# A change to a kernel

A Trainium2 kernel in raw Bass. Each change is traced through the code before it is run; then its result is given, and at the end why.

## The inputs

From the reference program:

~~~python
D_MODEL = 1024
BATCH = 1
SEQ = 256
DEPTH = 2
ATTN_WIDTH = D_MODEL // 2
HEAD_DIM = 64
N_ATTN_HEADS = ATTN_WIDTH // HEAD_DIM
DILATED_PATTERNS = ((128, 1), (512, 4), (2048, 16))
REL_BUCKETS = 32
REL_MAX_DISTANCE = 1024
SSM_WIDTH = D_MODEL - ATTN_WIDTH
SSM_GROUP = 16
SSM_GROUPS = SSM_WIDTH // SSM_GROUP
SSM_STATE = 64
STEP_MIN = 1e-3
STEP_MAX = 1e-1
PEER_HEADS = 8
PEER_KEYS = 128
PEER_EXPERTS = PEER_KEYS * PEER_KEYS
PEER_QUERY_DIM = 128
PEER_TOPK = 16
PEER_CHUNK = 128
EPS = 1e-6
NEG_INF = -1e30
kernel_name = "hybrid_dilated_attn_s5_peer_encoder"
_drawn_inputs = setup_inputs
def setup_inputs(seed: int = 0) -> dict:
    key = jax.random.key(seed)
    ks = jax.random.split(key, 24)
    f32 = jnp.float32
    def nrm(k, shape, scale):
        return jax.random.normal(k, shape, f32) * scale
    mix_in = 3 * ATTN_WIDTH + SSM_WIDTH
    ssm_shape = (DEPTH, 2, SSM_GROUPS, SSM_STATE)
    return {
        "x": nrm(ks[0], (BATCH, SEQ, D_MODEL), 1.0),
        "w_in": nrm(ks[1], (DEPTH, D_MODEL, mix_in), D_MODEL ** -0.5),
        "w_out": nrm(ks[2], (DEPTH, D_MODEL, D_MODEL), D_MODEL ** -0.5),
        "rel_bias": nrm(ks[3], (REL_BUCKETS, N_ATTN_HEADS), 0.5),
        "g_attn": 1.0 + nrm(ks[4], (DEPTH, ATTN_WIDTH), 0.05),
        "g_ssm": 1.0 + nrm(ks[5], (DEPTH, SSM_WIDTH), 0.05),
        "norm_mix": 1.0 + nrm(ks[6], (DEPTH, D_MODEL), 0.05),
        "norm_ffn": 1.0 + nrm(ks[7], (DEPTH, D_MODEL), 0.05),
        "lam_re": -0.5 + nrm(ks[8], ssm_shape, 0.01),
        "lam_im": math.pi * jnp.arange(SSM_STATE, dtype=f32) + nrm(ks[9], ssm_shape, 0.01),
        "log_step": jax.random.uniform(ks[10], (DEPTH, 2, SSM_GROUPS), f32,
                                       minval=math.log(STEP_MIN), maxval=math.log(STEP_MAX)),
        "b_re": nrm(ks[11], (DEPTH, 2, SSM_GROUPS, SSM_STATE, SSM_GROUP), (2 * SSM_GROUP) ** -0.5),
        "b_im": nrm(ks[12], (DEPTH, 2, SSM_GROUPS, SSM_STATE, SSM_GROUP), (2 * SSM_GROUP) ** -0.5),
        "c_re": nrm(ks[13], (DEPTH, 2, SSM_GROUPS, SSM_GROUP, SSM_STATE), (2 * SSM_STATE) ** -0.5),
        "c_im": nrm(ks[14], (DEPTH, 2, SSM_GROUPS, SSM_GROUP, SSM_STATE), (2 * SSM_STATE) ** -0.5),
        "d_skip": nrm(ks[15], (DEPTH, SSM_WIDTH), 1.0),
        "w_glu": nrm(ks[16], (DEPTH, SSM_WIDTH, 2 * SSM_WIDTH), SSM_WIDTH ** -0.5),
        "w_query": nrm(ks[17], (DEPTH, D_MODEL, PEER_HEADS * PEER_QUERY_DIM), D_MODEL ** -0.5),
        "sub_keys": nrm(ks[18], (DEPTH, 2, PEER_HEADS, PEER_KEYS, PEER_QUERY_DIM // 2),
                         (PEER_QUERY_DIM // 2) ** -0.5),
        "expert_u": nrm(ks[19], (DEPTH, PEER_EXPERTS, D_MODEL), D_MODEL ** -0.5),
        "expert_v": nrm(ks[20], (DEPTH, PEER_EXPERTS, D_MODEL), PEER_HEADS ** -0.5),
        "norm_final": 1.0 + nrm(ks[21], (D_MODEL,), 0.05),
    }
def setup_inputs(seed=0):
    import zlib
    import numpy as np
    out = dict(_drawn_inputs(seed))
    spreads = {}
    factors = {}
    for name, (base, spread) in spreads.items():
        noise = np.random.default_rng([zlib.crc32(name.encode()), seed]).standard_normal(out[name].shape)
        drawn = base * np.exp(spread * noise) if base else spread * noise
        out[name] = __import__('jax').numpy.asarray(drawn.astype(out[name].dtype))
    for name, factor in factors.items():
        out[name] = (out[name] * factor).astype(out[name].dtype)
    return out
~~~

## The kernel

This version passes the check below. Parts that the changes do not touch are left out, as marked.

~~~python
import concourse.bass as bass
from concourse import mybir
from contextlib import ExitStack
F32 = mybir.dt.float32
F32R = mybir.dt.float32r
U32 = mybir.dt.uint32
ALU = mybir.AluOpType
ACT = mybir.ActivationFunctionType
AX = mybir.AxisListType
P = 128
D = 1024
S = 256
DEPTH = 2
AW = 512
HD = 64
NH = 8
NQ = 4
DC = D // P
TT = S // P
NT = 8
PH = 8
PK = 128
TOPK = 16
EPS = 1e-6
ROUND = 12582912.0
GRID14 = 768.0
TWO_PI_A = 6.28125
TWO_PI_B = 0.0019353071795864769
INV_TWO_PI = 0.15915494309189535
TWO_PI_BELOW = 6.28318501
HALF_PI = 1.5707963267948966
LOWEST = -3.0e38
NCONST = 3 * P + 32
TOEP = 2 * S
EARLY = 32
HOT = 8
assert HOT * PK == D
def encoder(nc, x, w_in, w_out, w_glu, w_query, keys, expert_u, expert_v, rel_bias, gains,
            norm_final, ssm_par, ssm_b, ssm_c, consts, bucket_rows, out):
    ctx = ExitStack()
    with ctx:
        def sb(name, shape, dt=F32):
            return ctx.enter_context(nc.sbuf_tensor(name, shape, dt))
        def sem(name):
            return ctx.enter_context(nc.semaphore(name))
# ... lines 46 to 54 left out
        sel_T = sb("sel_T", [P, 3, S])
# ... lines 56 to 58 left out
        w_hl = [sb(f"w_hl{i}", [P, 2, S], F32R) for i in range(2)]
        u_raw = [sb(f"u_raw{i}", [P, DC, P]) for i in range(2)]
        v_raw_all = sb("v_raw", [P, 2 * D])
        v_raw = [v_raw_all[:, i * D:(i + 1) * D] for i in range(2)]
        u_all = v_raw_all[:, :].rearrange("p (q r t) -> p q r t", q=NQ, r=2)
        act_w = sb("act_w", [P, 2, S])
        hot1 = [v_raw[b][:, :].rearrange("p (j n) -> p j n", j=HOT) for b in range(2)]
        hot2 = [u_raw[b][:, :, :] for b in range(2)]
        arena = sb("arena", [P, PK * S])
        gates = arena[:, :].rearrange("p (c t) -> p c t", t=S)
        at = [0]
        def take(words):
            at[0] += words
            assert at[0] <= PK * S
            return arena[:, at[0] - words:at[0]]
        xs_f = take(TT * D)
        xs = xs_f.rearrange("p (a n) -> p a n", a=TT)
# ... lines 76 to 78 left out
        slots = take(4 * S)
        c_raw = slots[:, 0:NT * 2 * 32].rearrange("p (n r m) -> p n r m", n=NT, r=2)
        qT, kT = (slots[:, i * S:(i + 1) * S] for i in (2, 3))
        ssm = slots.rearrange("p (a n) -> p a n", a=TT)
        v_sb = take(TT * P).rearrange("p (a n) -> p a n", a=TT)
        attn = take(TT * AW).rearrange("p (a n) -> p a n", a=TT)
        assert at[0] >= EARLY * S
        hT_f = take(DC * S)
        hT = hT_f.rearrange("p (k t) -> p k t", k=DC)
        mixn = hT_f.rearrange("p (a n) -> p a n", a=TT)
        bias_f = take(NH * 3 * P)
        bias = bias_f.rearrange("p (h n) -> p h n", h=NH)
        big = at[0]
        tab = take(2 * NT * S).rearrange("p (s n t) -> p s n t", s=2, n=NT)
        turn_f = take(2 * 2 * S)
        turn = turn_f.rearrange("p (s r t) -> p s r t", s=2, r=2)
        turn2 = take(2 * 2 * S).rearrange("p (s r t) -> p s r t", s=2, r=2)
# ... lines 96 to 119 left out
        at[0] = big
        def again(words):
            return take(words)
# ... lines 123 to 134 left out
        pick = again(2 * TT * S).rearrange("p (b a i j) -> p b a i j", b=2, a=TT, i=TOPK)
        sel = again(3 * TT * PH * TOPK).rearrange("p (k a h j) -> p k a h j", k=3, a=TT, h=PH)
        gsum = again(TT * PH).rearrange("p (a h) -> p a h", a=TT)
        assert at[0] <= big + DC * D
        xb = xs
        gfin = arena[:, TT * D:TT * D + D]
        rel_sb = arena[0:33, 8192:8192 + NH]
        rows_sb = arena[0:33, 8704:8704 + TOEP]
        toep_sb = arena[0:NH, 9216:9216 + TOEP]
        ps = ctx.enter_context(nc.psum_tensor("ps", [P, 8, 512], F32))
        toep_d = nc.dram_tensor("toep_scratch", [NH, TOEP], F32, kind="Internal")
        x_d = nc.dram_tensor("x_scratch", [P, TT * D], F32, kind="Internal")
        s_const = sem("s_const")
        s_memset = sem("s_memset")
        s_xin = sem("s_xin")
# ... lines 150 to 152 left out
        s_toep_sb = sem("s_toep_sb")
        s_toep_d = sem("s_toep_d")
        s_gain = sem("s_gain")
        s_par = sem("s_par")
        s_bias = sem("s_bias")
# ... lines 158 to 161 left out
        s_tr = sem("s_tr")
        s_hT = sem("s_hT")
# ... lines 164 to 221 left out
        s_hot1 = sem("s_hot1")
        s_hot2 = sem("s_hot2")
        s_gated = sem("s_gated")
        s_hot_free = sem("s_hot_free")
        s_gmul = sem("s_gmul")
        s_gates = sem("s_gates")
# ... lines 228 to 241 left out
        block = ctx.enter_context(nc.Block())
        def col(ap, i, n=1):
            return ap[:, bass.ds(i, n)]
        def over(ap, n):
            return ap.unsqueeze(1).broadcast_to([ap.shape[0], n, ap.shape[1]])
        @block.sync
        def _(sp):
            sp.dma_start(cst[:, :], consts).then_inc(s_const, 16)
            sp.dma_start(xs, x.rearrange("(a p) n -> p a n", p=P)).then_inc(s_xin, 16)
            sp.wait_ge(s_relones, 1)
            sp.dma_start(rel_sb[0:32, :], rel_bias).then_inc(s_rel, 16)
            sp.dma_start(rows_sb, bucket_rows).then_inc(s_rel, 16)
            sp.wait_ge(s_toep_sb, 1)
            sp.dma_start(toep_d.ap(), toep_sb).then_inc(s_toep_d, 16)
            sp.wait_ge(s_toep_d, 16)
            overlap = bass.AP(toep_d, 0, [[1, P], [TOEP, NH], [1, 3 * P]])
            def load_u(l, c, s):
                sp.dma_start(u_raw[s][:, :, :], expert_u[bass.ds(l * PK + c, 1), :, :]
                             .rearrange("o p n -> (o p) n").rearrange("p (k n) -> p k n", k=DC)).then_inc(s_u_ld[s], 16)
            def load_v(l, c, s):
                sp.dma_start(v_raw[s][:, :], expert_v[bass.ds(l * PK + c, 1), :, :]
                             .rearrange("o p n -> (o p) n")).then_inc(s_v_ld[s], 16)
            with sp.Fori(0, DEPTH) as l:
                sp.wait_ge(s_layer, 1 + l)
                sp.dma_start(gain[:, :], gains[bass.ds(l, 1), :, :].rearrange("o p n -> (o p) n"))\
                    .then_inc(s_gain, 16)
                sp.dma_start(par, ssm_par[bass.ds(l, 1), :, :, :].rearrange("o p k n -> (o p) k n"))\
                    .then_inc(s_par, 16)
                sp.dma_start(bias, overlap).then_inc(s_bias, 16)
                for s in range(2):
                    load_u(l, s, s)
                def load_w(it, kind, n, signal):
                    sp.dma_start(w_slot[:, kind:kind + n, :, :],
                                 w_in[bass.ds(it, 1), :, kind * D:(kind + n) * D].rearrange("o p n -> (o p) n")
                                 .rearrange("p (m k n) -> p m k n", m=n, k=DC)).then_inc(signal, 16)
                def load_c(it):
                    sp.dma_start(c_raw, ssm_c[bass.ds(it, 1), :, :].rearrange("o p n -> (o p) n")
                                 .rearrange("p (n r m) -> p n r m", n=NT, r=2)).then_inc(s_c_ld, 16)
                def load_b(it, half):
                    sp.wait_ge(s_bu, NT * it + 4 + 4 * half)
                    n = NT * P
                    sp.dma_start(b_f[:, half * n:(half + 1) * n],
                                 ssm_b[bass.ds(it, 1), :, half * n:(half + 1) * n].rearrange("o p n -> (o p) n"))\
                        .then_inc(s_b_ld[half], 16)
                load_w(l * NQ, 3, 1, s_w_u)
                load_w(l * NQ, 0, 2, s_w_qk)
                load_w(l * NQ, 2, 1, s_w_v)
                load_c(l * NQ)
                with sp.Fori(0, NQ - 1) as q:
                    it = l * NQ + q
                    load_b(it, 0)
                    sp.wait_ge(s_proj, 3 * it + 4)
                    load_w(it + 1, 3, 1, s_w_u)
                    load_b(it, 1)
# ... lines 296 to 310 left out
                sp.wait_ge(s_x1, TT * (l + 1))
                sp.dma_start(x_d.ap(), xs_f).then_inc(s_spill, 16)
                def load_head(h, s):
                    ih = l * PH + h
                    sp.dma_start(wq_slot[:, s, :, :], w_query[bass.ds(ih, 1), :, :]
                                 .rearrange("o p n -> (o p) n").rearrange("p (k n) -> p k n", k=DC))\
                        .then_inc(s_wq[s], 16)
                    sp.dma_start(key_slot[:, s, :], keys[bass.ds(ih, 1), :, :]
                                 .rearrange("o p n -> (o p) n")).then_inc(s_wq[s], 16)
                def next_u(c, s):
                    sp.wait_ge(s_u_lo, l * PK + c - 1)
                    load_u(l, c, s)
                def next_v(c, s):
                    sp.wait_ge(s_v_lo, l * PK + c - 1)
                    load_v(l, c, s)
                for s in range(2):
                    load_head(s, s)
                with sp.Fori(0, PH // 2 - 1) as hp:
                    for s in range(2):
                        for j in range(4):
                            next_u(hp * 8 + s * 4 + j + 2, j % 2)
                        sp.wait_ge(s_sc, 1 + l * PH + hp * 2 + s + 1)
                        load_head(hp * 2 + s + 2, s)
                for j in range(8):
                    next_u(EARLY - 8 + j + 2, j % 2)
                sp.wait_ge(s_gates, 4 + (l + 1) * (S // 4))
                for s in range(2):
                    load_v(l, s, s)
                with sp.Fori(0, EARLY // 2) as i:
                    for s in range(2):
                        next_v(i * 2 + s + 2, s)
# ... lines 342 to 345 left out
                sp.wait_ge(s_wt, (l + 1) * PK)
                sp.dma_start(xs_f, x_d.ap()).then_inc(s_xback, 16)
            sp.wait_ge(s_layer, 1 + DEPTH)
            sp.dma_start(gfin, norm_final.partition_broadcast(P)).then_inc(s_gfin, 16)
# ... lines 350 to 353 left out
        def _(pe):
            pe.wait_ge(s_const, 16)
            pe.wait_ge(s_rel, 32)
            pe.matmul(ps[0:NH, 0, :], rel_sb, rows_sb, start=True, stop=True).then_inc(s_toep_mm, 1)
            def transposes(src, a, sem_done):
                for c in range(DC):
                    m = pe.transpose(ps[:, 2 * a + c // 4, (c % 4) * P:(c % 4 + 1) * P],
                                     src[:, a, c * P:(c + 1) * P], ident)
                    if c % 4 == 3:
                        m.then_inc(sem_done, 1)
            with pe.Fori(0, DEPTH) as l:
                pe.wait_ge(s_toep_sb, 1)
                for a in range(TT):
                    pe.wait_ge(s_xn, 4 * l + a + 1)
# ... lines 368 to 391 left out
                def b_product(q, n):
                    it = l * NQ + q
                    if n % 4 == 0:
                        pe.wait_ge(s_b_ld[n // 4 % 2], 16 * (it + n // NT + 1))
                    if n % NT == 0:
                        pe.wait_ge(s_u_sb, it + n // NT + 1)
                    pe.wait_ge(s_pp, it * NT + n + 1)
                    for r in range(2):
                        m = pe.matmul(ps[:, 5 + n % 2, r * S:(r + 1) * S], b_sb[:, n % NT, r, :],
                                      u_all[:, bass.ds(q + n // NT, 1), n % 2, :].rearrange("p o t -> p (o t)"),
                                      start=True, stop=True)
                    m.then_inc(s_bu, 1)
# ... lines 404 to 417 left out
                def scores(q, head):
                    it = l * NQ + q
                    pe.wait_ge(s_qk_sb, 1 + it + 1)
                    pe.wait_ge(s_attn, 1 + it)
                    for a in range(TT):
                        dst = ps[:, 2 + head, a * S:(a + 1) * S]
                        pe.matmul(dst, antiident, bias[:, bass.ds(q * 2 + head, 1), P - a * P:P - a * P + S]
                                  .rearrange("p o n -> p (o n)"), start=True, stop=False)
                        m = pe.matmul(dst, qT[head * HD:(head + 1) * HD, a * P:(a + 1) * P],
                                      kT[head * HD:(head + 1) * HD, :], start=False, stop=True)
                    m.then_inc(s_score, 1)
                def prob_transposes(q, head):
                    it = l * NQ + q
                    pe.wait_ge(s_exp, it * 2 + head + 1)
                    pe.wait_ge(s_pT, 1 + it * 2 + head)
                    for a in range(TT):
                        for b in range(TT):
                            o = a * S + b * P
                            m = pe.transpose(ps[:, 4, o:o + P], probs[:, 2 * head + a, b * P:(b + 1) * P],
                                             ident)
                    m.then_inc(s_ptr, 1)
                def values(q, head):
                    it = l * NQ + q
                    pe.wait_ge(s_v_sb, 1 + it + 1)
                    pe.wait_ge(s_pT, 1 + it * 2 + head + 1)
                    for a in range(TT):
                        s = 2 * head + a
                        for b in range(TT):
                            m = pe.matmul(ps[:, 2, s * HD:(s + 1) * HD], pT[:, a, b, :],
                                          v_sb[:, b, head * HD:(head + 1) * HD],
                                          start=(b == 0), stop=(b == TT - 1))
                    if head:
                        m.then_inc(s_pv, 1)
# ... lines 451 to 487 left out
                def w_out_half(a, half):
                    for k in range(DC):
                        m = pe.matmul(ps[:, 4 + 2 * a + half, :], mixT[:, k, a * P:(a + 1) * P],
                                      w_out_sb[:, k, half * 512:(half + 1) * 512],
                                      start=(k == 0), stop=(k == DC - 1))
                    m.then_inc(s_wo, 1)
# ... lines 494 to 507 left out
                transposes(xn, 1, s_tr)
                def up(c, s):
                    n = l * PK + c
                    pe.wait_ge(s_u_lo, n + 1)
                    pe.wait_ge(s_gelu, 2 + n - 1)
                    terms = ((0, 0), (0, 1), (1, 0))
                    for k in range(DC):
                        for j, (wp, hp_) in enumerate(terms):
                            m = pe.matmul(ps[:, 4 + s, 0:S], u_hl[s][:, wp, k, :], h_hl[:, hp_, k, :],
                                          start=(k == 0 and j == 0), stop=(k == DC - 1 and j == 2))
                    m.then_inc(s_u_mm, 1)
                def down(c, s, first=False, last=False):
                    n = l * PK + c
                    pe.wait_ge(s_v_lo, n + 1)
                    pe.wait_ge(s_wt, n + 1)
                    terms = ((0, 0), (0, 1), (1, 0))
                    for a in range(TT):
                        for j, (wp, vp) in enumerate(terms):
                            for half in range(2):
                                m = pe.matmul(ps[:, 2 * a + half, :], w_hl[s][:, wp, a * P:(a + 1) * P],
                                              v_hl[s][:, vp, half * 512:(half + 1) * 512],
                                              start=(first and j == 0), stop=(last and j == 2))
                    m.then_inc(s_v_mm, 1)
                with pe.Fori(0, PH // 2) as hp:
                    for s in range(2):
                        ih = l * PH + hp * 2 + s
                        if s == 0:
                            pe.wait_ge(s_hT, (2 * l + 2) * 4)
                        pe.wait_ge(s_wq[s], 32 * (l * (PH // 2) + hp + 1))
                        for k in range(DC):
                            m = pe.matmul(ps[:, 6, 0:S], wq_slot[:, s, k, :], hT[:, k, :],
# ... lines 539 to 547 left out
                                m = pe.matmul(ps[:, half, a * PK:(a + 1) * PK],
                                              qh[half * 64:half * 64 + 64, a * P:(a + 1) * P],
                                              key_slot[half * 64:half * 64 + 64, s, :], start=True, stop=True)
                        m.then_inc(s_sc, 1)
                        for j in range(2):
                            up(hp * 8 + s * 4 + j + 2, j)
                pe.wait_ge(s_sel, l + 1)
                for k in range(3):
                    for a in range(TT):
                        m = pe.transpose(ps[:, 2 + k // 2, (k % 2) * S + a * P:(k % 2) * S + (a + 1) * P],
                                         sel[:, k, a, :, :].rearrange("p h j -> p (h j)"), ident)
                m.then_inc(s_seltr, 1)
                with pe.Fori(0, S // 16) as i:
                    pe.wait_ge(s_selT, l + 1)
                    for j in range(16):
                        if j % 4 == 0:
                            pe.wait_ge(s_gates, (l * (S // 16) + i) * 4 + j // 4 + 1)
                        if j % HOT == 0:
                            batch = (l * (S // 16) + i) * 2 + j // HOT
                            pe.wait_ge(s_hot2, batch + 1)
                            pe.wait_ge(s_gated, batch + 1)
                        m = pe.matmul(ps[:, j // 4, (j % 4) * P:(j % 4 + 1) * P], hot2[j // HOT][:, j % HOT, :],
                                      hot1[j // HOT][:, j % HOT, :], start=True, stop=True)
                        if j % 4 == 3:
                            m.then_inc(s_hot_free, 1)
                down(0, 0, first=True)
                down(1, 1)
                with pe.Fori(0, EARLY // 2 - 1) as i:
                    for s in range(2):
                        down(i * 2 + s + 2, s)
                up(EARLY, 0)
                with pe.Fori(0, (PK - EARLY) // 2 - 1) as i:
                    up(i * 2 + EARLY + 1, 1)
                    down(i * 2 + EARLY, 0)
                    up(i * 2 + EARLY + 2, 0)
                    down(i * 2 + EARLY + 1, 1)
                up(PK - 1, 1)
                down(PK - 2, 0)
                down(PK - 1, 1, last=True)
        @block.scalar
        def _(act):
            def fenced():
                act.activation(fence[0:1, 0:1], fence[0:1, 1:2], ACT.Copy)
            act.wait_ge(s_toep_mm, 1)
            act.activation(toep_sb, ps[0:NH, 0, :], ACT.Copy).then_inc(s_toep_sb, 1)
            act.wait_ge(s_memset, 1)
            def squares(src, n, j, scratch):
                return act.activation(scratch[:, 0:n], src, ACT.Square, accum_out=stat[:, j:j + 1])
            with act.Fori(0, DEPTH) as l:
                act.wait_ge(s_xin, 16)
                act.wait_ge(s_layer, 1 + l)
                for a in range(TT):
                    squares(xs[:, a, :], D, a, turn_f)
                    act.drain()
                    act.activation(stat[:, 2 + a:3 + a], stat[:, a:a + 1], ACT.Sqrt, bias=eps_c,
                                   scale=1.0 / D).then_inc(s_rms, 1)
                act.wait_ge(s_par, 16 * (l + 1))
                act.activation(sm[:, 0, :], par[:, 2, :], ACT.Exp).then_inc(s_p1, 1)
                act.wait_ge(s_p2, l + 1)
# ... lines 607 to 612 left out
                def angles(q, half):
                    tiles = slice(half * NT // 2, (half + 1) * NT // 2)
                    act.wait_ge(s_turns, 2 * (l * NQ + q) + half + 1)
                    act.activation(tab[:, 1, tiles, :], tab[:, 0, tiles, :], ACT.Abs)
                    act.drain()
                    act.activation(tab[:, 0, tiles, :], tab[:, 0, tiles, :], ACT.Sin, scale=TWO_PI_BELOW)
                    act.activation(tab[:, 1, tiles, :], tab[:, 1, tiles, :], ACT.Sin, scale=-TWO_PI_BELOW,
                                   bias=half_pi_c).then_inc(s_tab, 1)
                def copy_u(q):
                    act.drain()
                    act.wait_ge(s_proj, 3 + 3 * (l * NQ + q) + 1)
                    fenced()
                    for r, src in enumerate((ps[:, 1, S:2 * S], ps[:, 1, S:2 * S][:, ::-1])):
                        m = act.activation(u_all[:, bass.ds(q, 1), r, :].rearrange("p o t -> p (o t)"), src, ACT.Copy)
                    m.then_inc(s_u_sb, 1)
                def copy_qk(q):
                    act.wait_ge(s_proj, 3 + 3 * (l * NQ + q) + 2)
                    act.activation(qT, ps[:, 0, 0:S], ACT.Copy, scale=HD ** -0.5)
                    act.activation(kT, ps[:, 0, S:2 * S], ACT.Copy).then_inc(s_qk_sb, 1)
                def copy_v(q):
                    act.wait_ge(s_proj, 3 + 3 * (l * NQ + q) + 3)
                    act.wait_ge(s_pv, 1 + l * NQ + q)
                    act.activation(v_sb, ps[:, 1, 0:S].rearrange("p (a n) -> p a n", a=TT), ACT.Copy)\
                        .then_inc(s_v_sb, 1)
                def copy_c(q):
                    it = l * NQ + q
                    act.wait_ge(s_c_tmp, 1 + it + 1)
                    act.wait_ge(s_y, 2 + it * NT)
                    act.activation(c_sb[:, 0, :, :], c_tmp[:, 0, :, :], ACT.Copy)
                    act.activation(c_sb[:, 1, :, :], c_tmp[:, 0, :, :], ACT.Copy, scale=-1.0)
                    act.activation(c_sb[:, 2, :, :], c_tmp[:, 2, :, :], ACT.Copy).then_inc(s_c, 1)
# ... lines 644 to 682 left out
                for a in range(TT):
# ... lines 684 to 689 left out
                    act.activation(stat[:, 20 + 2 * a:22 + 2 * a], stat[:, 16 + 2 * a:18 + 2 * a], ACT.Sqrt,
                                   bias=eps_c, scale=1.0 / AW).then_inc(s_rms, 1)
                def high_u(c, s, pair):
                    act.wait_ge(s_u_ld[s], 16 * (l * (PK // 2) + pair + 1))
                    act.wait_ge(s_u_mm, 2 + l * PK + c - 1)
                    act.activation(u_hl[s][:, 0, :, :], u_raw[s][:, :, :], ACT.Copy).then_inc(s_u_hi, 1)
                high_u(0, 0, 0)
                high_u(1, 1, 0)
# ... lines 698 to 706 left out
                def high_v(c, s, pair):
                    act.wait_ge(s_v_ld[s], 16 * (l * (PK // 2) + pair + 1))
                    act.wait_ge(s_v_mm, 2 + l * PK + c - 1)
                    act.activation(v_hl[s][:, 0, :], v_raw[s][:, :], ACT.Copy).then_inc(s_v_hi, 1)
                def gelu_early(c, s):
                    act.drain()
                    act.wait_ge(s_u_mm, 2 + l * PK + c + 1)
                    fenced()
                    act.activation(gates[:, bass.ds(c, 1), :].rearrange("p o t -> p (o t)"), ps[:, 4 + s, 0:S],
                                   ACT.Gelu).then_inc(s_gelu, 1)
                def gelu(c, s):
                    n = l * PK + c
                    act.wait_ge(s_u_mm, 2 + n + 1)
                    act.wait_ge(s_wt, n - 1)
                    act.activation(act_w[:, s, :], ps[:, 4 + s, 0:S], ACT.Gelu).then_inc(s_gelu, 1)
                with act.Fori(0, PH // 2) as hp:
                    for s in range(2):
# ... lines 724 to 734 left out
                        act.activation(sc, ps[:, 0:2, 0:S].rearrange("p b (a n) -> p b a n", a=TT), ACT.Copy)\
                            .then_inc(s_sc_sb, 1)
                        for j in range(2):
                            c = hp * 8 + s * 4 + j + 2
                            gelu_early(c, j)
                            high_u(c + 2, j, hp * 4 + s * 2 + 2)
                act.wait_ge(s_topd, l + 1)
                act.activation(sel[:, 2, :, :, :], sel[:, 2, :, :, :], ACT.Exp).then_inc(s_gexp, 1)
                act.wait_ge(s_seltr, l + 1)
                act.activation(sel_T[:, 0:2, :], ps[:, 2, :].rearrange("p (k t) -> p k t", k=2), ACT.Copy)
                act.activation(sel_T[:, 2, :], ps[:, 3, 0:S], ACT.Copy).then_inc(s_selT, 1)
                with act.Fori(0, S // 16) as i:
                    for j in range(4):
                        act.drain()
                        act.wait_ge(s_gmul, (l * (S // 16) + i) * 4 + j + 1)
                        fenced()
                        act.activation(gates[:, EARLY:PK, bass.ds(i * 16 + j * 4, 4)],
                                       ps[:, j, :].rearrange("p (t c) -> p c t", c=PK)[:, EARLY:PK, :],
                                       ACT.Copy).then_inc(s_gates, 1)
                high_v(0, 0, 0)
                high_v(1, 1, 0)
# ... lines 756 to 773 left out
            act.drain()
            act.activation(stat[:, 2:4], stat[:, 0:2], ACT.Sqrt, bias=eps_c, scale=1.0 / D).then_inc(s_rms, 1)
        @block.vector
        def _(dve):
            dve.memset(rel_sb, 1.0).then_inc(s_relones, 1)
            dve.memset(fence[:, :], 0.0)
            dve.memset(eps_c, EPS)
# ... lines 781 to 791 left out
            def tt(o, a, b, op):
                return dve.tensor_tensor(o, a, b, op)
            with dve.Fori(0, DEPTH) as l:
                def normed(a, count):
                    dve.wait_ge(s_rms, count)
                    dve.reciprocal(stat[:, 4 + a:5 + a], stat[:, 2 + a:3 + a])
                    dve.drain()
                    dve.tensor_scalar(xn[:, a, :], xs[:, a, :], stat[:, 4 + a:5 + a], None, ALU.mult)\
                        .then_inc(s_xn, 1)
                def gained(dst, a, g, transposed, count, done):
                    for j in range(2):
                        dve.wait_ge(transposed, count + 2 * a + j + 1)
                        tt(dst[:, 4 * j:4 * j + 4, a * P:(a + 1) * P],
                           ps[:, 2 * a + j, :].rearrange("p (c t) -> p c t", c=4),
                           g[:, 4 * j:4 * j + 4].unsqueeze(2).broadcast_to([P, 4, P]), ALU.mult).then_inc(done, 1)
# ... lines 807 to 835 left out
                def wide(i):
                    return sm[:, i, :].unsqueeze(2).broadcast_to([P, n_all, 32])
# ... lines 838 to 890 left out
                def two(j, n):
                    return over(tab[:, j, n % NT, :], 2)
                def turn_in(q, n):
                    s, it = n % 2, l * NQ + q
                    if n % 4 == 0:
                        dve.wait_ge(s_tab, 2 * it + n // 4 + 1)
                    dve.wait_ge(s_bu, NT + it * NT + n + 1)
                    dve.wait_ge(s_drive, it * NT + n + 1)
                    src = ps[:, 5 + s, :].rearrange("p (r t) -> p r t", r=2)
                    tt(turn[:, s, :, :], src, two(1, n), ALU.mult)
                    tt(turn2[:, s, :, :], src, two(0, n), ALU.mult).then_inc(s_pp, 1)
                def scan(q, n):
                    s, it = n % 2, l * NQ + q
                    dve.wait_ge(s_drive, 2 + it * NT + n + 1)
                    dve.wait_ge(s_y, it * NT + n + 1)
                    r_all = col(mag, q * NT + n).broadcast_to([P, S])
                    for r in range(2):
                        dve.tensor_tensor_scan(state[:, s, r, :], r_all, drive[:, s, r, :], 0.0,
                                               ALU.mult, ALU.add).then_inc(s_state, 1)
                    dve.wait_ge(s_state, 4 + 2 * (it * NT + n + 1))
                    tt(outs[:, s, :, :], state[:, s, :, :], two(0, n), ALU.mult).then_inc(s_outs, 1)
                def row_max(q, head):
                    dve.wait_ge(s_score, (l * NQ + q) * 2 + head + 1)
                    dve.tensor_reduce(stat[:, 8 + 2 * head:10 + 2 * head],
                                      ps[:, 2 + head, :].rearrange("p (a n) -> p a n", a=TT), AX.X, ALU.max,
                                      negate=True).then_inc(s_max, 1)
                def attn_out(q):
                    dve.wait_ge(s_pv, 1 + l * NQ + q + 1)
                    dve.reciprocal(stat[:, 24:28], stat[:, 12:16])
                    dve.drain()
                    for s in range(4):
                        m = dve.tensor_scalar(attn[:, s % 2, bass.ds((q * 2 + s // 2) * HD, HD)],
                                              ps[:, 2, s * HD:(s + 1) * HD], stat[:, 24 + s:25 + s], None,
                                              ALU.mult)
                    m.then_inc(s_attn, 1)
# ... lines 926 to 955 left out
                def gated_mix(a):
                    dve.wait_ge(s_sig, l * TT + a + 1)
                    tt(ssm[:, a, :], ps[:, 2 * a, :], ssm[:, a, :], ALU.mult).then_inc(s_ssm, 1)
                    dve.wait_ge(s_rms, 6 * l + 2 + a + 1)
                    r = 20 + 2 * a
                    dve.reciprocal(stat[:, r:r + 2], stat[:, r:r + 2])
                    dve.drain()
                    dve.tensor_scalar(mixn[:, a, 0:AW], attn[:, a, :], stat[:, r:r + 1], None, ALU.mult)
                    dve.tensor_scalar(mixn[:, a, AW:D], ssm[:, a, :], stat[:, r + 1:r + 2], None, ALU.mult)\
                        .then_inc(s_mixn, 1)
                def add_x(a, half):
                    dve.wait_ge(s_wo, 4 * l + 2 * a + half + 1)
                    o = xs[:, a, half * 512:(half + 1) * 512]
                    m = tt(o, o, ps[:, 4 + 2 * a + half, :], ALU.add)
                    if half:
                        m.then_inc(s_x1, 1)
                def low_h(a):
                    dve.wait_ge(s_hhi, TT * l + a + 1)
                    cols = slice(a * P, (a + 1) * P)
                    tt(h_hl[:, 1, :, cols], hT[:, :, cols], h_hl[:, 0, :, cols].bitcast(F32), ALU.subtract)\
                        .then_inc(s_hlo, 1)
# ... lines 977 to 1044 left out
                dve.drain()
                dve.reciprocal(gsum, gsum)
                dve.drain()
                tt(sel[:, 2, :, :, :], sel[:, 2, :, :, :], gsum.unsqueeze(3).broadcast_to([P, TT, PH, TOPK]),
                   ALU.mult).then_inc(s_sel, 1)
                def hot_rows(i, b):
                    n = (l * (S // 16) + i) * 2 + b
                    t = i * 16 + b * HOT
                    for j, (rows, done) in enumerate(((hot1, s_hot1), (hot2, s_hot2))):
                        dve.wait_ge(s_hot_free, 2 * n + 2)
                        tt(rows[b], over(iota, HOT),
                           sel_T[:, j, bass.ds(t, HOT)].unsqueeze(2).broadcast_to([P, HOT, PK]),
                           ALU.is_equal).then_inc(done, 1)
                def gate_early(i, b):
                    for g in (2 * b, 2 * b + 1):
                        dve.wait_ge(s_hot_free, 4 + (l * (S // 16) + i) * 4 + g + 1)
                        place = gates[:, 0:EARLY, bass.ds(i * 16 + g * 4, 4)]
                        tt(place, place, ps[:, g, :].rearrange("p (t c) -> p c t", c=PK)[:, 0:EARLY, :],
                           ALU.mult).then_inc(s_gmul, 1)
                dve.wait_ge(s_selT, l + 1)
                dve.memset(fence[:, 2:3], 0.0)
                dve.wait_ge(s_u_lo, l * PK + EARLY + 2)
                dve.wait_ge(s_gelu, 2 + l * PK + EARLY)
                hot_rows(0, 0)
                with dve.Fori(0, S // 16 - 1) as i:
                    hot_rows(i, 1)
                    gate_early(i, 0)
                    hot_rows(i + 1, 0)
                    gate_early(i, 1)
                hot_rows(S // 16 - 1, 1)
                gate_early(S // 16 - 1, 0)
                gate_early(S // 16 - 1, 1)
                def low_v(c, s):
                    dve.wait_ge(s_v_hi, l * PK + c + 1)
                    tt(v_hl[s][:, 1, :], v_raw[s][:, :], v_hl[s][:, 0, :].bitcast(F32), ALU.subtract)\
                        .then_inc(s_v_lo, 1)
                def weights_early(c, s):
                    dve.wait_ge(s_v_mm, 2 + l * PK + c - 1)
                    g = gates[:, bass.ds(c, 1), :].rearrange("p o t -> p (o t)")
                    dve.tensor_scalar(w_hl[s][:, 0, :], g, 1.0, None, ALU.mult)
                    dve.drain()
                    tt(w_hl[s][:, 1, :], g, w_hl[s][:, 0, :].bitcast(F32), ALU.subtract).then_inc(s_wt, 1)
                def weights(c, s):
                    n = l * PK + c
                    dve.wait_ge(s_gelu, 2 + n + 1)
                    dve.wait_ge(s_v_mm, 2 + n - 1)
                    g = gates[:, bass.ds(c, 1), :].rearrange("p o t -> p (o t)")
                    tt(w_hl[s][:, 0, :], act_w[:, s, :], g, ALU.mult)
                    tt(act_w[:, s, :], act_w[:, s, :], g, ALU.mult)
                    dve.drain()
                    tt(w_hl[s][:, 1, :], act_w[:, s, :], w_hl[s][:, 0, :].bitcast(F32), ALU.subtract)\
                        .then_inc(s_wt, 1)
# ... lines 1097 to 1102 left out
                with dve.Fori(0, (PK - EARLY) // 2 - 1) as i:
                    dve.wait_ge(s_gates, 4 + (l + 1) * (S // 4))
                    for s in range(2):
                        c = i * 2 + s + EARLY
# ... lines 1107 to 1127 left out
        def _(pool):
            def tt(o, a, b, op):
                return pool.tensor_tensor(o, a, b, op)
            def low_u(l, c, s):
                pool.wait_ge(s_u_hi, l * PK + c + 1)
                tt(u_hl[s][:, 1, :, :], u_raw[s][:, :, :], u_hl[s][:, 0, :, :].bitcast(F32), ALU.subtract)\
                    .then_inc(s_u_lo, 1)
            with pool.Fori(0, DEPTH) as l:
                def c_terms(q):
                    it = l * NQ + q
                    def f(i):
                        return sm[:, i, bass.ds(q * NT, NT)].unsqueeze(2).broadcast_to([P, NT, 32])
                    cre, cim = c_raw[:, :, 0, :], c_raw[:, :, 1, :]
                    pool.drain()
                    pool.wait_ge(s_coef, l + 1)
                    pool.wait_ge(s_c_ld, 16 * (it + 1))
                    pool.wait_ge(s_c, 1 + it)
                    tt(fence[:, 3:4], fence[:, 4:5], fence[:, 4:5], ALU.add)
                    tt(c_tmp[:, 0, :, :], cre, f(17), ALU.mult)
# ... lines 1147 to 1152 left out
                def drives(q, n):
                    s, it = n % 2, l * NQ + q
                    pool.wait_ge(s_pp, 2 + it * NT + n + 1)
                    pool.wait_ge(s_state, 2 * (it * NT + n) + 2)
                    tt(drive[:, s, 0, :], turn[:, s, 0, :], turn2[:, s, 1, :], ALU.add)
                    tt(drive[:, s, 1, :], turn[:, s, 1, :], turn2[:, s, 0, :], ALU.subtract).then_inc(s_drive, 1)
                def turn_out(q, n):
                    it = l * NQ + q
                    pool.wait_ge(s_state, 4 + 2 * (it * NT + n + 1))
                    pool.wait_ge(s_y, it * NT + n + 1)
                    tt(outc[:, n % 2, :, :], state[:, n % 2, :, :], over(tab[:, 1, n % NT, :], 2), ALU.mult)\
                        .then_inc(s_outc, 1)
                def mix_block(q, more):
                    for n in range(1, NT + 1 if more else NT):
                        if n + 1 < NT or more:
                            drives(q, n + 1)
                        turn_out(q, n)
                        if n == 5 and more:
                            c_terms(q + 1)
# ... lines 1172 to 1176 left out
                    mix_block(q, True)
                mix_block(NQ - 1, False)
                with pool.Fori(0, EARLY // 2 + 1) as i:
                    for s in range(2):
                        low_u(l, i * 2 + s, s)
                with pool.Fori(0, S // 16) as i:
                    for b in range(2):
                        pool.drain()
                        pool.wait_ge(s_hot1, (l * (S // 16) + i) * 2 + b + 1)
                        tt(fence[:, 3:4], fence[:, 4:5], fence[:, 4:5], ALU.add)
                        tt(hot1[b], hot1[b], sel_T[:, 2, bass.ds(i * 16 + b * HOT, HOT)].unsqueeze(2)
                           .broadcast_to([P, HOT, PK]), ALU.mult).then_inc(s_gated, 1)
                with pool.Fori(0, (PK - EARLY) // 2 - 1) as i:
                    for s in range(2):
                        low_u(l, i * 2 + s + EARLY + 2, s)
def kernel(x, w_in, w_out, rel_bias, g_attn, g_ssm, norm_mix, norm_ffn, lam_re, lam_im, log_step,
# ... lines 1193 to 1197 left out
    L = DEPTH
    def lay(a, shape, perm, to):
        return np.ascontiguousarray(np.asarray(a).reshape(shape).transpose(perm).reshape(to))
    def columns(a, n):
        return np.asarray(a).reshape(L, n, P).transpose(0, 2, 1)
# ... lines 1203 to 1212 left out
    def per_state(a):
        return np.asarray(a).reshape(L, 2, NQ, 4, 2, 64).transpose(0, 4, 5, 2, 3, 1).reshape(L, P, 32)
# ... lines 1215 to 1250 left out
    args = [nc.dram_tensor(f"in_{k}", a.shape, mybir.dt.from_np(a.dtype), kind="ExternalInput").ap()
            for k, a in ins.items()]
    args.append(nc.dram_tensor("out_x", (S, D), F32, kind="ExternalOutput").ap())
# ... lines 1254 to 1257 left out
~~~

## The check

Each version is built for the chip and then run in the instruction-level simulator with its race detector on. The run must end, and the outputs must be finite and agree with the reference within bounds. A version can fail by a data race, a semaphore race, a deadlock, NaN or inf, wrong values, a read of memory that it has not written, or a refusal by the build. The simulator fills memory that was never written with NaN and refuses most reads of bytes that still belong to an earlier tile. The race detector takes semaphore waits and drains, with what follows from them, as order. Queue order serves between TensorE's matmuls and transposes, except in the row-tile case below; on another engine it does not order a compute instruction's write after an earlier compute instruction's read, whatever the distance. It also counts as data races, when nothing orders them, two engines on one PSUM bank and 32-partition quadrant, reads included; two matmuls from different row tiles of one tiling mode into one bank and quadrant; and two Pool instructions in which different Q7 cores both read or both write the same 16 partitions, the cores being counted from each operand's start partition. A wait on an engine's compute instruction covers its earlier compute instructions. Most reads of SBUF or PSUM bytes last written under another tensor's name are refused, padding included.

## Change 1, to the kernel above

~~~diff
--- before.py
+++ after.py
@@ -32,9 +32,11 @@
 LOWEST = -3.0e38
 NCONST = 3 * P + 32
 TOEP = 2 * S
-EARLY = 32
-HOT = 8
-assert HOT * PK == D
+WITH_HEADS = 4 * PH
+EARLY = WITH_HEADS + 4
+HOT = 4
+BATCHES = 4
+assert HOT * BATCHES * PK == 2 * D
 def encoder(nc, x, w_in, w_out, w_glu, w_query, keys, expert_u, expert_v, rel_bias, gains,
             norm_final, ssm_par, ssm_b, ssm_c, consts, bucket_rows, out):
     ctx = ExitStack()
@@ -62,8 +64,9 @@
         v_raw = [v_raw_all[:, i * D:(i + 1) * D] for i in range(2)]
         u_all = v_raw_all[:, :].rearrange("p (q r t) -> p q r t", q=NQ, r=2)
         act_w = sb("act_w", [P, 2, S])
-        hot1 = [v_raw[b][:, :].rearrange("p (j n) -> p j n", j=HOT) for b in range(2)]
-        hot2 = [u_raw[b][:, :, :] for b in range(2)]
+        hot1 = [v_raw[b // 2][:, b % 2 * HOT * PK:(b % 2 + 1) * HOT * PK].rearrange("p (j n) -> p j n", j=HOT)
+                for b in range(BATCHES)]
+        hot2 = [u_raw[b // 2][:, b % 2 * HOT:(b % 2 + 1) * HOT, :] for b in range(BATCHES)]
         arena = sb("arena", [P, PK * S])
         gates = arena[:, :].rearrange("p (c t) -> p c t", t=S)
         at = [0]
@@ -82,10 +85,11 @@
         ssm = slots.rearrange("p (a n) -> p a n", a=TT)
         v_sb = take(TT * P).rearrange("p (a n) -> p a n", a=TT)
         attn = take(TT * AW).rearrange("p (a n) -> p a n", a=TT)
-        assert at[0] >= EARLY * S
+        assert at[0] >= WITH_HEADS * S
         hT_f = take(DC * S)
         hT = hT_f.rearrange("p (k t) -> p k t", k=DC)
         mixn = hT_f.rearrange("p (a n) -> p a n", a=TT)
+        assert at[0] >= EARLY * S
         bias_f = take(NH * 3 * P)
         bias = bias_f.rearrange("p (h n) -> p h n", h=NH)
         big = at[0]
@@ -246,14 +250,12 @@
             return ap.unsqueeze(1).broadcast_to([ap.shape[0], n, ap.shape[1]])
         @block.sync
         def _(sp):
+            for a in range(TT):
+                sp.dma_start(xs[:, a, :], x[a * P:(a + 1) * P, :]).then_inc(s_xin, 16)
             sp.dma_start(cst[:, :], consts).then_inc(s_const, 16)
-            sp.dma_start(xs, x.rearrange("(a p) n -> p a n", p=P)).then_inc(s_xin, 16)
             sp.wait_ge(s_relones, 1)
             sp.dma_start(rel_sb[0:32, :], rel_bias).then_inc(s_rel, 16)
             sp.dma_start(rows_sb, bucket_rows).then_inc(s_rel, 16)
-            sp.wait_ge(s_toep_sb, 1)
-            sp.dma_start(toep_d.ap(), toep_sb).then_inc(s_toep_d, 16)
-            sp.wait_ge(s_toep_d, 16)
             overlap = bass.AP(toep_d, 0, [[1, P], [TOEP, NH], [1, 3 * P]])
             def load_u(l, c, s):
                 sp.dma_start(u_raw[s][:, :, :], expert_u[bass.ds(l * PK + c, 1), :, :]
@@ -267,9 +269,6 @@
                     .then_inc(s_gain, 16)
                 sp.dma_start(par, ssm_par[bass.ds(l, 1), :, :, :].rearrange("o p k n -> (o p) k n"))\
                     .then_inc(s_par, 16)
-                sp.dma_start(bias, overlap).then_inc(s_bias, 16)
-                for s in range(2):
-                    load_u(l, s, s)
                 def load_w(it, kind, n, signal):
                     sp.dma_start(w_slot[:, kind:kind + n, :, :],
                                  w_in[bass.ds(it, 1), :, kind * D:(kind + n) * D].rearrange("o p n -> (o p) n")
@@ -285,8 +284,12 @@
                         .then_inc(s_b_ld[half], 16)
                 load_w(l * NQ, 3, 1, s_w_u)
                 load_w(l * NQ, 0, 2, s_w_qk)
+                load_c(l * NQ)
                 load_w(l * NQ, 2, 1, s_w_v)
-                load_c(l * NQ)
+                sp.wait_ge(s_toep_d, 16)
+                sp.dma_start(bias, overlap).then_inc(s_bias, 16)
+                for s in range(2):
+                    load_u(l, s, s)
                 with sp.Fori(0, NQ - 1) as q:
                     it = l * NQ + q
                     load_b(it, 0)
@@ -331,8 +334,8 @@
                             next_u(hp * 8 + s * 4 + j + 2, j % 2)
                         sp.wait_ge(s_sc, 1 + l * PH + hp * 2 + s + 1)
                         load_head(hp * 2 + s + 2, s)
-                for j in range(8):
-                    next_u(EARLY - 8 + j + 2, j % 2)
+                for c in range(WITH_HEADS - 8, EARLY):
+                    next_u(c + 2, c % 2)
                 sp.wait_ge(s_gates, 4 + (l + 1) * (S // 4))
                 for s in range(2):
                     load_v(l, s, s)
@@ -551,6 +554,8 @@
                         m.then_inc(s_sc, 1)
                         for j in range(2):
                             up(hp * 8 + s * 4 + j + 2, j)
+                for j in range(EARLY - WITH_HEADS):
+                    up(WITH_HEADS + j, j % 2)
                 pe.wait_ge(s_sel, l + 1)
                 for k in range(3):
                     for a in range(TT):
@@ -559,29 +564,26 @@
                 m.then_inc(s_seltr, 1)
                 with pe.Fori(0, S // 16) as i:
                     pe.wait_ge(s_selT, l + 1)
-                    for j in range(16):
-                        if j % 4 == 0:
-                            pe.wait_ge(s_gates, (l * (S // 16) + i) * 4 + j // 4 + 1)
-                        if j % HOT == 0:
-                            batch = (l * (S // 16) + i) * 2 + j // HOT
-                            pe.wait_ge(s_hot2, batch + 1)
-                            pe.wait_ge(s_gated, batch + 1)
-                        m = pe.matmul(ps[:, j // 4, (j % 4) * P:(j % 4 + 1) * P], hot2[j // HOT][:, j % HOT, :],
-                                      hot1[j // HOT][:, j % HOT, :], start=True, stop=True)
-                        if j % 4 == 3:
-                            m.then_inc(s_hot_free, 1)
+                    for b in range(BATCHES):
+                        batch = (l * (S // 16) + i) * BATCHES + b
+                        pe.wait_ge(s_gates, batch + 1)
+                        pe.wait_ge(s_hot2, batch + 1)
+                        pe.wait_ge(s_gated, batch + 1)
+                        for j in range(HOT):
+                            m = pe.matmul(ps[:, b, j * P:(j + 1) * P], hot2[b][:, j, :], hot1[b][:, j, :],
+                                          start=True, stop=True)
+                        m.then_inc(s_hot_free, 1)
+                for s in range(2):
+                    up(EARLY + s, s)
                 down(0, 0, first=True)
                 down(1, 1)
                 with pe.Fori(0, EARLY // 2 - 1) as i:
                     for s in range(2):
                         down(i * 2 + s + 2, s)
-                up(EARLY, 0)
                 with pe.Fori(0, (PK - EARLY) // 2 - 1) as i:
-                    up(i * 2 + EARLY + 1, 1)
-                    down(i * 2 + EARLY, 0)
-                    up(i * 2 + EARLY + 2, 0)
-                    down(i * 2 + EARLY + 1, 1)
-                up(PK - 1, 1)
+                    for s in range(2):
+                        down(i * 2 + EARLY + s, s)
+                        up(i * 2 + EARLY + s + 2, s)
                 down(PK - 2, 0)
                 down(PK - 1, 1, last=True)
         @block.scalar
@@ -590,13 +592,15 @@
                 act.activation(fence[0:1, 0:1], fence[0:1, 1:2], ACT.Copy)
             act.wait_ge(s_toep_mm, 1)
             act.activation(toep_sb, ps[0:NH, 0, :], ACT.Copy).then_inc(s_toep_sb, 1)
+            act.wait_ge(s_toep_sb, 1)
+            act.dma_start(toep_d.ap(), toep_sb).then_inc(s_toep_d, 16)
             act.wait_ge(s_memset, 1)
             def squares(src, n, j, scratch):
                 return act.activation(scratch[:, 0:n], src, ACT.Square, accum_out=stat[:, j:j + 1])
             with act.Fori(0, DEPTH) as l:
-                act.wait_ge(s_xin, 16)
                 act.wait_ge(s_layer, 1 + l)
                 for a in range(TT):
+                    act.wait_ge(s_xin, 16 * (a + 1))
                     squares(xs[:, a, :], D, a, turn_f)
                     act.drain()
                     act.activation(stat[:, 2 + a:3 + a], stat[:, a:a + 1], ACT.Sqrt, bias=eps_c,
@@ -738,6 +742,10 @@
                             c = hp * 8 + s * 4 + j + 2
                             gelu_early(c, j)
                             high_u(c + 2, j, hp * 4 + s * 2 + 2)
+                for j in range(EARLY - WITH_HEADS):
+                    c = WITH_HEADS + j
+                    gelu_early(c, j % 2)
+                    high_u(c + 2, j % 2, c // 2 + 1)
                 act.wait_ge(s_topd, l + 1)
                 act.activation(sel[:, 2, :, :, :], sel[:, 2, :, :, :], ACT.Exp).then_inc(s_gexp, 1)
                 act.wait_ge(s_seltr, l + 1)
@@ -1048,32 +1056,31 @@
                 tt(sel[:, 2, :, :, :], sel[:, 2, :, :, :], gsum.unsqueeze(3).broadcast_to([P, TT, PH, TOPK]),
                    ALU.mult).then_inc(s_sel, 1)
                 def hot_rows(i, b):
-                    n = (l * (S // 16) + i) * 2 + b
-                    t = i * 16 + b * HOT
+                    n = (l * (S // 16) + i) * BATCHES + b
                     for j, (rows, done) in enumerate(((hot1, s_hot1), (hot2, s_hot2))):
-                        dve.wait_ge(s_hot_free, 2 * n + 2)
+                        dve.wait_ge(s_hot_free, n + 1)
                         tt(rows[b], over(iota, HOT),
-                           sel_T[:, j, bass.ds(t, HOT)].unsqueeze(2).broadcast_to([P, HOT, PK]),
+                           sel_T[:, j, bass.ds(i * 16 + b * HOT, HOT)].unsqueeze(2).broadcast_to([P, HOT, PK]),
                            ALU.is_equal).then_inc(done, 1)
                 def gate_early(i, b):
-                    for g in (2 * b, 2 * b + 1):
-                        dve.wait_ge(s_hot_free, 4 + (l * (S // 16) + i) * 4 + g + 1)
-                        place = gates[:, 0:EARLY, bass.ds(i * 16 + g * 4, 4)]
-                        tt(place, place, ps[:, g, :].rearrange("p (t c) -> p c t", c=PK)[:, 0:EARLY, :],
-                           ALU.mult).then_inc(s_gmul, 1)
+                    dve.wait_ge(s_hot_free, BATCHES + (l * (S // 16) + i) * BATCHES + b + 1)
+                    place = gates[:, 0:EARLY, bass.ds(i * 16 + b * HOT, HOT)]
+                    tt(place, place, ps[:, b, :].rearrange("p (t c) -> p c t", c=PK)[:, 0:EARLY, :],
+                       ALU.mult).then_inc(s_gmul, 1)
                 dve.wait_ge(s_selT, l + 1)
                 dve.memset(fence[:, 2:3], 0.0)
                 dve.wait_ge(s_u_lo, l * PK + EARLY + 2)
                 dve.wait_ge(s_gelu, 2 + l * PK + EARLY)
                 hot_rows(0, 0)
+                hot_rows(0, 1)
                 with dve.Fori(0, S // 16 - 1) as i:
-                    hot_rows(i, 1)
-                    gate_early(i, 0)
-                    hot_rows(i + 1, 0)
-                    gate_early(i, 1)
-                hot_rows(S // 16 - 1, 1)
-                gate_early(S // 16 - 1, 0)
-                gate_early(S // 16 - 1, 1)
+                    for b in range(BATCHES):
+                        hot_rows(i + (b + 2) // BATCHES, (b + 2) % BATCHES)
+                        gate_early(i, b)
+                for b in range(BATCHES):
+                    if b < 2:
+                        hot_rows(S // 16 - 1, b + 2)
+                    gate_early(S // 16 - 1, b)
                 def low_v(c, s):
                     dve.wait_ge(s_v_hi, l * PK + c + 1)
                     tt(v_hl[s][:, 1, :], v_raw[s][:, :], v_hl[s][:, 0, :].bitcast(F32), ALU.subtract)\
@@ -1180,9 +1187,9 @@
                     for s in range(2):
                         low_u(l, i * 2 + s, s)
                 with pool.Fori(0, S // 16) as i:
-                    for b in range(2):
+                    for b in range(BATCHES):
                         pool.drain()
-                        pool.wait_ge(s_hot1, (l * (S // 16) + i) * 2 + b + 1)
+                        pool.wait_ge(s_hot1, (l * (S // 16) + i) * BATCHES + b + 1)
                         tt(fence[:, 3:4], fence[:, 4:5], fence[:, 4:5], ALU.add)
                         tt(hot1[b], hot1[b], sel_T[:, 2, bass.ds(i * 16 + b * HOT, HOT)].unsqueeze(2)
                            .broadcast_to([P, HOT, PK]), ALU.mult).then_inc(s_gated, 1)
~~~

### Trace

1. The hunks, in order.
 - Constants: `EARLY` 32→36, `WITH_HEADS`=32, `HOT` 8→4, `BATCHES`=4.
 - `hot1`/`hot2`: four half-slot views of `v_raw`/`u_raw`.
 - Arena asserts around `hT_f`.
 - SP prologue: x in two DMAs on `s_xin`; the `toep_d` store and its waits leave SP.
 - SP loop: `bias` and the first `load_u` move after the weight loads, behind `s_toep_d`; `load_c` moves ahead of the V weights.
 - SP `next_u` for c = 24..35.
 - PE: four more `up`, hot matmuls in four batches, `up(36)` and `up(37)` ahead of the downs, new down/up loop.
 - ACT: issues the `toep_d` DMA; `s_xin` waits per half; four more `gelu_early`/`high_u`.
 - DVE: `hot_rows`/`gate_early` per batch, led by two.
 - Pool: gating over `BATCHES`.

2. Views. `HOT * BATCHES * PK` = 4·4·128 = 2048 = 2·D. `hot1[b]` takes `v_raw[b // 2]` columns 0..511 or 512..1023, viewed [128, 4, 128]. `hot2[b]` takes `u_raw[b // 2]` rows 0..3 or 4..7. Each pair of views is disjoint and in bounds, under the same tensor names as before.

3. x load. SP issues two DMAs back to back: `sp.dma_start(xs[:, a, :], x[a * P:(a + 1) * P, :]).then_inc(s_xin, 16)`. No wait stands between them. ACT, in layer 0, a = 0, executes `act.wait_ge(s_xin, 16 * (a + 1))`, so it waits for 16; at a = 1 it waits for 32. Can the 16 be met by increments other than those of the first DMA? The semaphore ends at 32, to which each DMA contributes 16. The Trainium skill's DMA page says that the engines a DMA runs on finish independently, each posting its own +1, and that with two DMAs in flight on one semaphore a wait for the first multiple can pass before the first DMA has landed, because the second one's completions fill the count. Sharing SP's queue does not help: the page says completion is not FIFO per issuing engine. The other shared counters differ: `pe.wait_ge(s_rel, 32)` waits for the full total of both DMAs, and `s_u_ld[s]` is one semaphore per slot. Before the change one DMA gave 16, and 16 was the total. So the wait at a = 0 looks like one that different increments can meet, and `squares(xs[:, 0, :], ...)` depends on it. If it is a fault, it stands in the first layer's first trip.

4. Toeplitz path. ACT writes `toep_sb`, waits on its own `s_toep_sb`, then issues `act.dma_start(toep_d.ap(), toep_sb).then_inc(s_toep_d, 16)`. Issue from ACT is legal, and the wait orders the DMA's read after the write. SP waits for `s_toep_d` 16 before loading `bias`, so the DRAM read follows the store.

5. What did the removed SP wait also protect? `toep_sb` is `arena[0:NH, 9216:9728]`. `hT_f` starts at the end of `attn`, which is at least word 8192, and is 2048 words long. The takes of lines 76 to 78 are left out, so its exact start is not shown. With a start in 8192..9216, `hT` covers `toep_sb`. Formerly SP waited for `s_toep_d` before the `gain` load, so anything waiting for `s_gain` followed the DMA's read. Now the gain load precedes `sp.wait_ge(s_toep_d, 16)`. `gained` writes `hT` after `s_tr`, which follows PE, `s_xn`, `s_rms` and ACT; ACT only issued the DMA and waited for no completion. A likely second fault follows: DVE's write of `hT` against the DMA's read of `toep_sb`. The first call of `gained` is in left-out lines, so this stays probable rather than certain, and it comes after step 3's wait.

6. Early experts. The hp loop ends at c = 3·8+4+1+2 = 31. The new trips are c = 32..35. ACT's pair argument `c // 2 + 1` gives 17, 17, 18, 18, continuing the old `hp * 4 + s * 2 + 2`, whose last value is 16. SP's Fori loads 2..25, then the new loop loads 26..37. Pool runs 36//2+1 = 19 trips, lowering 0..37. DVE waits for `s_u_lo` l·128+38 before writing `hot2`, so `u_raw` is free.

7. Do the gates of c = 32..35 (words 8192..9215) overwrite `hT` while PE reads it? `gelu_early(32)` waits for `s_u_mm` of `up(32)`, which PE issues after head 7's query matmuls reading `hT[:, k, :]`. Matmuls complete in program order, so the wait covers them. The earlier `low_h` read reaches PE through `s_hlo` only in unprinted lines, and every such `up` needs `h_hl`. No fault is shown.

8. Hot counters. The old code implies a start value of 4 in `s_hot_free`: `4 + ... + g + 1`. Batch n waits for n+1, that is 4+(n−3), so batch n−4 is done, which owned the same views. n = 0 waits for 1 and passes; n = 4 waits for 5, batch 0 done; layer 0's last, n = 63, waits for 64, batch 59 done. `gate_early` waits for 4+n+1, batch n itself. PE's `s_gates` n+1, with the same start 4, means bank b was emptied by ACT. `s_hot1`, `s_hot2` and `s_gated` each rise once per batch and are compared with batch+1. ACT's `s_gmul` index keeps four per i.

9. Deadlock in the lead-by-two? The prologue makes batches 0 and 1. At i = 0 DVE makes 2, gates 0, makes 3, gates 1, makes (1,0), which needs batch 0 done, gates 2, makes (1,1), gates 3. At i = 15 it makes 2 and 3 and gates all four. Each wait concerns an earlier batch, so there is no cycle.

10. Late PE order. `up(36)` waits for `s_gelu` 37 and `up(37)` for 38; early gelus bring 2+36 = 38. The loop has (128−36)/2−1 = 45 trips: the first gives down(36), up(38), down(37), up(39); the last, i = 44, gives down(124), up(126), down(125), up(127). Then come down(126) and down(127). `up(38)` waits for `s_gelu` 39, gelu 36, whose own waits are for `up(36)` and `s_wt` 35. Banks 4 and 5 stay apart from the downs' 0..3. Closed.

11. Weighing. The steps on the hot batches and experts show no fault. Two remain: the `s_xin` threshold of 16 with two DMAs in flight, likely and met at ACT's first load wait; and the probable `toep_sb`/`hT` race later in layer 0. The former is met first, so the forecast is a semaphore race on `s_xin`.

Verdict before the run: it fails with a semaphore race (chance of passing: 5 in 100).

### Result

The version failed with a data race.

~~~text
RaceCondition: Single-core race (core 0)
WRITE(arena) without proper synchronization with prior op READ(arena) that updates s_toep_d to 16, but this WRITE only waited on s_toep_d >= 0. The prior op is SDMA packets on HWDGE queue of Activation (qActDynamicHW) engines 0,1,2,3,4,5,6,7 (#0 on engine 0).
Prior Instruction I-1979 : ACT DMACopy wait:S[s_toep_sb]>=1 out=[dt.float32@toep_scratch_set:[[512, 8], [1, 512]]] in=[dt.float32@arena_set+9216:[[32768, 8], [1, 512]]] queue=qActDynamicHW mode=Copy oob_is_err=True cce_op=AluOpType.bypass single_packet=False ant_dge_precooked=True  update:S[s_toep_d]+=16
Current Instruction I-2810 : DVE TensorTensor wait:S[s_tr]>=R[DVE_tmp_2807] out=[dt.float32@arena_set+8448:[[32768, 128], [256, 4], [1, 128]]] in=[dt.float32@ps_set:[[4096, 128], [1, 512]], dt.float32@gain_set:[[28, 128], [1, 4], [0, 128]]] op=AluOpType.mult  update:S[s_hT]++1
~~~

## Trying a fix

Step 5 found this fault: `gained`'s write from word 8448 reaches words 9216 to 9343, `toep_sb`, still read by ACT's `s_toep_d` DMA; DVE's knowledge of that semaphore is 0. A direct wait repairs it. Step 3's shared `s_xin` threshold is replaced too, with a separate counter.

~~~diff
--- before.py
+++ after.py
@@ -152,4 +152,5 @@
         s_memset = sem("s_memset")
         s_xin = sem("s_xin")
+        s_xin1 = sem("s_xin1")
         s_rel = sem("s_rel")
         s_relones = sem("s_relones")
@@ -252,5 +253,5 @@
         def _(sp):
             for a in range(TT):
-                sp.dma_start(xs[:, a, :], x[a * P:(a + 1) * P, :]).then_inc(s_xin, 16)
+                sp.dma_start(xs[:, a, :], x[a * P:(a + 1) * P, :]).then_inc((s_xin, s_xin1)[a], 16)
             sp.dma_start(cst[:, :], consts).then_inc(s_const, 16)
             sp.wait_ge(s_relones, 1)
@@ -601,5 +602,5 @@
                 act.wait_ge(s_layer, 1 + l)
                 for a in range(TT):
-                    act.wait_ge(s_xin, 16 * (a + 1))
+                    act.wait_ge((s_xin, s_xin1)[a], 16)
                     squares(xs[:, a, :], D, a, turn_f)
                     act.drain()
@@ -808,4 +809,5 @@
                         .then_inc(s_xn, 1)
                 def gained(dst, a, g, transposed, count, done):
+                    dve.wait_ge(s_toep_d, 16)
                     for j in range(2):
                         dve.wait_ge(transposed, count + 2 * a + j + 1)
~~~

The wait for the full 16 orders every `hT` write by `gained` after the Toeplitz read. ACT issues that DMA before its loop and needs nothing from `gained` for it, so no cycle arises. Each half of `xs` now has its own total of 16. One semaphore is added; a left-out use of `s_xin` above 16 would deadlock. A later race in the reordered expert work, hidden by the first stop, is the main remaining risk. Chance of passing: 77 in 100.

The patched version passed the check.

The pass confirms that the wait in `gained` orders its `hT` writes after the DMA's read; the patched version was not run on a chip. It cures the fault. It gives up any overlap of `gained` with the Toeplitz store, and one wait ahead of DVE's loop would also do. The `s_xin1` hunks were not tested alone, so the pass does not show that the check needed them.

## Why change 1 failed

Before the change SP's `sp.wait_ge(s_toep_d, 16)` stood ahead of its loop, so the `gain` load and likely, through `s_gain`, `gained` came after the store had finished. The deciding rule comes from the message and the Trainium skill's DMA page: only the full semaphore count shows that a DMA has finished, and issuing it shows nothing. A chip could store a corrupted bias table too; not run.

The trace in hindsight. Step 5 found the reported pair, "DVE's write of `hT` against the DMA's read of `toep_sb`", yet called it only probable, and step 11 ranked it second. Its range for the start, 8192..9216, is where `hT` covers all of `toep_sb`; for a race an overlap is enough, and a start as late as 9727 still meets it. The call of `gained` and the start of `hT` were not printed, so the hedge was fair, but the printed chain spoke for ranking it higher: after issuing the DMA, ACT goes on, and `squares`, `normed` and the transposes show no wait for `s_toep_d`.

Steps 3 and 11 went wrong as a forecast. They took the wait for 16 on `s_xin`, with two DMAs in flight, for the fault that the check would report. The reported write reads PSUM from bank 0, so it is `gained`'s for a = 0; it comes after `s_tr`, and so by the chain of step 5 after ACT's `s_xin` wait for 16, and the run had not stopped at that wait. By the Trainium skill's DMA page such a wait, if nothing else orders it, can pass before the first DMA has landed. The patched version gives each half its own semaphore.

To carry over. When a DMA moves to another issuing queue, or its completion wait moves later or goes, list every later writer of the DMA's source bytes, under every alias, and find what orders each one after the DMA's read, such as a wait on its semaphore that reaches it. Issuing the DMA from an engine in the writer's chain does not supply that wait.
